# Transformer block with latent attention, retention heads and squared-ReLU feed-forward

A Trainium2 kernel in Tile, and a series of changes to it. Each change is traced through the code, then its result is given.

Weight blocks are loaded into three `raw` tiles and split into a rounded part and a remainder, for which `wsp` has five slots each, so that three TensorE products per pair accumulate in PSUM. Each call of `unit()` advances every generator in `side` by one `next` and splits up to two more weight pieces, which interleaves attention steps with projection matmuls. `ret_proj` goes over eight weight pairs; those in `RET_SEVEN` use seven block products, whose separate sums lie in four `wk` banks until `ret_gather` combines them. `lhl`, `att` and `xm` follow each other in the one slot of the pool `mid`. Semaphores are derived from the accesses to tiles, so the order in which the generators issue their work decides what each access sees.

## The inputs

The reference program's inputs, by name, type and shape:

~~~text
x: float32 [1, 256, 2048]
positions: int32 [1, 256]
w_in: float32 [1, 2048, 5440]
q_norm_g: float32 [1, 768]
w_uq: float32 [1, 768, 1536]
kv_norm_g: float32 [1, 512]
w_uk: float32 [1, 512, 1024]
w_uv: float32 [1, 512, 1024]
ret_gn_g: float32 [1, 1024]
w_out: float32 [1, 2048, 2048]
ln1_g: float32 [1, 2048]
ln1_b: float32 [1, 2048]
w_up: float32 [1, 2048, 8192]
w_down: float32 [1, 8192, 2048]
ln2_g: float32 [1, 2048]
ln2_b: float32 [1, 2048]
~~~

## The kernel

This version passes the check below. Parts that the changes do not touch are left out, as marked.

~~~python
from contextlib import ExitStack
import numpy as np
import concourse.bass as bass
import concourse.tile as tile
from concourse import mybir
from concourse._compat import with_exitstack
F32 = mybir.dt.float32
F32R = mybir.dt.float32r
I32 = mybir.dt.int32
AF = mybir.ActivationFunctionType
ALU = mybir.AluOpType
P = 128
D = 2048
S = 256
KT = D // P
CHUNK = 64
H = 8
EPS = 1e-5
ALPHA = 2.0 ** 0.25
ROPE_BASE = 10000.0
SCALE = float(192.0 ** -0.5)
NMLA = 1344
MAGIC = 12582912.0
TWO_PI = 6.283185307179586
# ... lines 25 to 28 left out
HALF_PI = 1.5707963267948966
PI_LO = 3.1415925
NRAW = 3
ORDER = (tuple(range(16)), (14, 15, 11, 12, 13) + tuple(range(11)))
SEVEN = ((4, 7, 9, 12, 14, 17, 19, 22, 25, 27), (2, 4, 7, 9, 12, 14, 17, 19, 22))
STORED = (12, 9, 22, 25, 4, 7)
SEVEN_PARTS = ('s0', 's1', 'w0', 's2', 'w2', 's3', 'w1', 'w3')
X1_AT = ((1, 2), 16)
UP_STEP = 1
FIRST_SUMS = (3, 5, 6)
LATE_AT = 5
UP_HOLD = 1
HOLD_STEP = 0
UP_WAIT = 1
RET_SEVEN = ((), (1, 2, 4, 5), (), ())
RET_ROWS = (14, 12, 6, 4)
RET_FREE_AT = 3
RET_SUMS_AT = 4
UP_PAIRS = (2, 3, 5, 6)
UP_SEVEN = ((), (3, 5)) + 6 * (UP_PAIRS,)
NHELD = 4
STAGE_AT = 24
NSLOT = 5
X_AFTER = {0: (1, 1), 1: (2, 2), 3: (4, 4), 6: (8, 4), 10: (12, 4)}
class Cols:
    def __init__(self, pieces, width):
        self.pieces = pieces
        self.width = width
    def __getitem__(self, key):
        i, a = divmod(key[1].start, self.width)
        return self.pieces[i][:, a:a + key[1].stop - key[1].start]
class Job:
    def __init__(self, load, pieces, slotted):
# ... lines 62 to 65 left out
        self.left = None
        self.seven = False
        self.held = False
        self.hi = []
# ... lines 70 to 93 left out
):
    nc = tc.nc
    ctx.enter_context(tc.manual_schedule())
    stat = ctx.enter_context(tc.tile_pool(name="stat", bufs=2))
    const = ctx.enter_context(tc.tile_pool(name="const", bufs=1))
    slab = ctx.enter_context(tc.tile_pool(name="slab", bufs=3))
    mid = ctx.enter_context(tc.tile_pool(name="mid", bufs=1))
    wraw = ctx.enter_context(tc.tile_pool(name="wraw", bufs=NRAW))
    wsp = ctx.enter_context(tc.tile_pool(name="wsp", bufs=NSLOT))
    work_cm = tc.tile_pool(name="work", bufs=1)
    work = work_cm.__enter__()
    psum = ctx.enter_context(tc.tile_pool(name="psum", bufs=4, space=bass.MemoryType.PSUM))
    def acc(name):
        return psum.tile([P, 512], F32, tag="acc", name=name)
    def bank(name):
        return psum.tile([P, 512], F32, tag="wk", name=name)
    jobs = []
    holders = []
    state = {"dma": 0, "job": 0, "unit": 0}
    def load_ahead(upto):
        raws = sum(j.raw_user for j in jobs[:upto]) + NRAW
        while state["dma"] < len(jobs):
            job = jobs[state["dma"]]
            if job.raw_user and sum(j.raw_user for j in jobs[:state["dma"] + 1]) > raws:
                break
            job.load()
            state["dma"] += 1
    def left(job):
        if job.left is None:
            job.left = list(range(len(job.pieces)))
            if job.slots is None:
                job.slots = [i if job.slotted else None for i in job.left]
        return job.left
    def next_piece(force):
        while state["job"] < len(jobs) and not left(jobs[state["job"]]):
            state["job"] += 1
        if state["job"] == len(jobs):
            return False
        job = jobs[state["job"]]
        if job.held:
            return False
        load_ahead(state["job"])
        i = job.left[0]
        if job.slots[i] is not None and not force and len(holders) >= NSLOT and not holders[-NSLOT][0]:
            loose = [p for p in job.left if job.slots[p] is None]
            if not loose:
                return False
            i = loose[0]
# ... lines 142 to 146 left out
    def use(job, n=None):
        while any(n is None or i < n for i in left(job)):
            next_piece(True)
        return Cols(job.hi, job.width), Cols(job.lo, job.width)
    def use_slot(job, w):
        while any(job.slots[i] == w for i in left(job)):
            next_piece(True)
    def free(job, pieces=None):
        for i, f in enumerate(job.free):
            if pieces is None or i in pieces:
                f[0] = True
    def raw_tile(job, name):
        job.raw = wraw.tile([P, 2048], F32, tag="raw", name=name)
        return job.raw
    def weights(src, n, name, into=None, width=1024, cuts=None):
        job = Job(None, [], into is None)
        job.width = width
        spans = list(zip(cuts, cuts[1:])) if cuts else [(0, n)]
        def load():
            raw = raw_tile(job, f"raw_{name}")
            for i, (a, b) in enumerate(spans):
                (nc.scalar if name == "mla0" and i == 0 else nc.sync).dma_start(raw[:, a:b], src[:, a:b])
        def piece(i):
            a, m = i * width, min(width, n - i * width)
            if into is None:
                hi = wsp.tile([P, 1024], F32R, tag="hi", name=f"hi_{name}_{i}")
                lo = wsp.tile([P, 1024], F32R, tag="lo", name=f"lo_{name}_{i}")
            else:
                hi, lo = into(i)
            job.hi.append(hi)
            job.lo.append(lo)
            for o, e in spans if cuts else ((a, a + m),):
                o, e = max(o, a) - a, min(e, a + m) - a
                if o < e:
                    r = job.raw[:, a + o:a + e]
                    nc.scalar.copy(hi[:, o:e], r)
                    nc.vector.tensor_sub(lo[:, o:e], r, hi[:, o:e].bitcast(F32))
        job.load = load
        job.pieces = [lambda i=i: piece(i) for i in range((n + width - 1) // width)]
        job.free = [[False] for _ in job.pieces]
        jobs.append(job)
        return job
# ... lines 189 to 194 left out
    side = []
    def unit(pieces=2):
        state["unit"] += 1
        for g in list(side):
            if next(g, "end") == "end":
                side.remove(g)
        for _ in range(pieces):
            if not next_piece(False):
                break
    xhl = slab.tile([P, KT, 512], F32R, tag="slab", name="xhl")
    ml = slab.tile([P, 8192], F32, tag="slab", name="ml")
    xraw = ml[:, 0:KT * S]
    mix = slab.tile([P, KT, 512], F32R, tag="slab", name="mix")
    def x_job(k0, n):
        def load(job):
            nc.sync.dma_start(xraw[:, k0 * S:(k0 + n) * S], x_t[:, k0 * S:(k0 + n) * S])
        def piece():
            v = xraw[:, k0 * S:(k0 + n) * S].rearrange("p (k t) -> p k t", k=n)
            nc.vector.tensor_copy(xhl[:, k0:k0 + n, 0:S], v)
            nc.vector.tensor_sub(xhl[:, k0:k0 + n, S:], v, xhl[:, k0:k0 + n, 0:S].bitcast(F32))
        other(load, [piece]).raw_user = False
    ident = const.tile([P, P], F32, name="ident")
    mask = const.tile([P, P], F32, name="mask")
    invf = const.tile([P, 96], F32, name="invf")
    gn = const.tile([P, 50], F32, name="gn")
    mhalf = const.tile([P, 4], F32, name="mhalf")
    pos_i = const.tile([P, 2], I32, name="pos_i")
    pos_f = const.tile([P, 2], F32, name="pos_f")
    cos = const.tile([P, 2, 96], F32, name="cos")
    sin = const.tile([P, 2, 96], F32, name="sin")
    warm = const.tile([P, P], F32, name="warm")
    identr = const.tile([P, P], F32R, name="identr")
    def constants():
# ... lines 228 to 234 left out
        ang = work.tile([P, 2, 96], F32, tag="q2", name="ang", bufs=2)
        kk = work.tile([P, 2, 96], F32, tag="t2", name="kk")
# ... lines 237 to 251 left out
    def rsqrt_eps(dst, src, n):
        t = stat.tile([P, 4], F32, tag="rs", name="rs")
        nc.vector.tensor_scalar(t[:, :n], src, EPS, None, op0=ALU.add)
        nc.gpsimd.tensor_tensor(dst, t[:, :n], mhalf[:, :n], op=ALU.pow)
    def rot(dst1, dst2, raw, cs, sn, n, w):
# ... lines 257 to 259 left out
        t = work.tile([P, 512], F32, tag="t2", name="t2")
# ... lines 261 to 264 left out
        nc.vector.tensor_add(dst2, v[:, n:2 * n], t[:, 0:n])
    def xstat(accs, steps, widths, first, last, tb, banks=None):
        for i, (hl, kt, hi, lo, off) in enumerate(steps):
            h = hl[:, kt, tb * P:(tb + 1) * P]
            l = hl[:, kt, S + tb * P:S + (tb + 1) * P]
            for x_part, w_part, fst, lst in ((h, hi, True, False), (h, lo, False, False), (l, hi, False, True)):
                a = off
                for j, w in enumerate(widths):
                    if banks is None or j in banks:
                        nc.tensor.matmul(accs[j][:, :w], x_part, w_part[:, a:a + w],
                                         start=first and fst and i == 0,
                                         stop=last and lst and i == len(steps) - 1)
                    a += w
# ... lines 278 to 285 left out
    def weights_pair(name, load, half, columns, sums=None, seven=False, into=None):
        job = Job(None, [], into is None or None in into)
        def shaped(t, like):
            return t if len(like.shape) == 2 else t.rearrange("p (f c) -> p f c", c=P)
        def split(i, src, n=1024):
            if into is None or into[i] is None:
                hi = wsp.tile([P, 1024], F32R, tag="hi", name=f"hi_{name}_{i}")
                lo = wsp.tile([P, 1024], F32R, tag="lo", name=f"lo_{name}_{i}")
            else:
                o = into[i] * 2048
                hi, lo = extra["sx"][:, o:o + 1024], extra["sx"][:, o + 1024:o + 2048]
            job.hi[i] = hi
            job.lo[i] = lo
            h, l = shaped(hi[:, 0:n], src), shaped(lo[:, 0:n], src)
            nc.scalar.copy(h, src)
            nc.vector.tensor_sub(l, src, h.bitcast(F32))
        def token_part():
            if sums:
                job.rest = sums()
        def first():
            a, b, t13 = columns(job, extra["t13"])
            nc.vector.tensor_sub(t13, a, b)
            if sums:
                job.rest()
        def second():
            b12, b22 = half(job, 0, 4, 8), half(job, 1, 4, 8)
            nc.vector.tensor_sub(b12, b22, shaped(extra["t13"][:, 0:512], b22))
        def third():
            b21 = half(job, 1, 0, 4)
            nc.vector.tensor_sub(shaped(extra["t4"], b21), b21, half(job, 0, 4, 8))
        job.load = lambda: load(job)
        job.seven = seven
        if not seven:
            job.pieces = [lambda e=e: split(e, half(job, e, 0, 8)) for e in range(2)]
            job.slots = [e if into is None or into[e] is None else None for e in range(2)]
        else:
            parts = {"s0": token_part, "s1": first, "s2": second, "s3": third,
                     "w0": lambda: split(0, half(job, 1, 0, 8)), "w1": lambda: split(1, half(job, 0, 0, 8)),
                     "w2": lambda: split(2, extra["t13"]), "w3": lambda: split(3, extra["t4"], 512)}
            job.pieces = [parts[p] for p in SEVEN_PARTS]
            job.slots = [int(p[1]) if p[0] == "w" else None for p in SEVEN_PARTS]
        job.hi, job.lo = [None] * 4, [None] * 4
        job.free = [[False] for _ in range(4 if seven else 2)]
        jobs.append(job)
        return job
    def sums_view(t):
        return t.rearrange("p (i h c) -> p i h c", i=4, h=2)
    def seven_products(job, x, k, sums, cb, mb, first, last, done=None):
        for a, w, o, pb, alone in ((("x", 1, 0), 0, 0, cb[0][0], False), (("s", 3), 0, 512, cb[0][1], False),
                                   (("s", 0), 2, 0, mb[2], True), (("s", 2), 2, 512, mb[3], True),
                                   (("x", 0, 0), 1, 0, mb[0], True), (("s", 1), 1, 512, mb[1], True),
                                   (("x", 1, 1), 3, 0, cb[1][0], False)):
            use_slot(job, w)
            if a[0] == "x":
                h, l = (x[:, k + a[1], i * S + a[2] * P:i * S + (a[2] + 1) * P] for i in range(2))
            else:
                h, l = (sums[:, a[1], i] for i in range(2))
            hi, lo = job.hi[w][:, o:o + 512], job.lo[w][:, o:o + 512]
            for x_part, w_part, fst, lst in ((h, hi, True, False), (h, lo, False, False), (l, hi, False, True)):
                nc.tensor.matmul(pb, x_part, w_part, start=alone and first and fst, stop=alone and last and lst)
            if o or w == 3:
                free(job, (w,))
                if done and w == 1:
                    side.append(done)
                unit()
    x_job(0, 1)
    j_mla, j_ret, j_out = [], [], []
    for k in range(KT):
        j_mla.append(weights(w_mla[k], NMLA, f"mla{k}", cuts=(0, 512, 1024, NMLA) if k < 2 else None))
        if k in X_AFTER:
            x_job(*X_AFTER[k])
    def half_pair(name, src, seven):
        def load(job):
            nc.sync.dma_start(raw_tile(job, f"raw_{name}"), src)
        def half(job, e, i, j):
            return job.raw[:, e * 1024 + i * P:e * 1024 + j * P]
        def columns(job, t):
            return (job.raw.rearrange("p (e j c) -> p e j c", e=2, j=2)[:, :, 1],
                    job.raw[:, 0:1024].rearrange("p (j c) -> p j c", j=2), t.rearrange("p (j c) -> p j c", j=2))
        return weights_pair(name, load, half, columns, None, seven)
    def ret_jobs(c):
        j_ret.append([half_pair(f"ret{c}_{kp}", w_ret[c, kp], kp in RET_SEVEN[c]) for kp in range(KT // 2)])
        for kp in RET_SEVEN[c][:1]:
            j_ret[c][kp].held = True
    ret_pairs = sorted({kp for some in RET_SEVEN for kp in some})
    def ret_sums(kp):
        k = RET_ROWS[ret_pairs.index(kp)]
        return sums_view(mix[:, k:k + 2].rearrange("p k t -> p (k t)"))
    def ret_token_sums():
        for kp in ret_pairs:
            st = work.tile([P, 4, P], F32, tag="qk", name="st", bufs=2)
            r0, r1 = (xraw[:, k * S:(k + 1) * S] for k in (2 * kp, 2 * kp + 1))
            v = ret_sums(kp)
            nc.vector.tensor_add(st[:, 0], r0[:, P:], r1[:, P:])
            nc.vector.tensor_sub(st[:, 2], r0[:, 0:P], r0[:, P:])
            nc.vector.tensor_sub(st[:, 1], st[:, 0], r0[:, 0:P])
            nc.vector.tensor_sub(st[:, 3], r1[:, 0:P], st[:, 1])
            yield
            nc.scalar.copy(v[:, :, 0], st)
            yield
            nc.vector.tensor_sub(v[:, :, 1], st, v[:, :, 0].bitcast(F32))
# ... lines 387 to 393 left out
    def staged_out(i):
        def into(j):
            if i == 0:
                t = work.tile([P, 2048], F32R, tag="big", name=f"wsx{j}", bufs=2)
                return t[:, 0:1024], t[:, 1024:2048]
            if "out" not in staged:
                staged["out"] = slab.tile([P, 8192], F32R, tag="slab", name="wst")
            o = (2 * i - 2 + j) * 2048
            return staged["out"][:, o:o + 1024], staged["out"][:, o + 1024:o + 2048]
        return into
    for half in range(2):
        row = []
        for i in range(KT // 2):
            kp = (i + H // 2) % (KT // 2)
            n = i - (KT // 2 - 3)
            row.append(weights(w_out[half, kp], 2048, f"wo{half}{kp}",
                               into=staged_out(n) if half and n >= 0 else None))
        j_out.append(row)
    norm_rows = {}
    def row_job(i):
        def load(job):
            norm_rows[i] = raw_tile(job, f"row{i}")
            nc.sync.dma_start(norm_rows[i], ln_rows[i:i + 1].partition_broadcast(P))
        other(load, [])
    def x1_job(half):
        a = half * 1024
        rows = []
        def load(job):
            rows.append(raw_tile(job, f"x1row{half}"))
            for i in range(2):
                nc.sync.dma_start(rows[0][:, i * 1024:(i + 1) * 1024],
                                  ln_rows[i:i + 1, a:a + 1024].partition_broadcast(P))
        def piece(i, tb):
            c = xt[:, tb, a:a + 1024]
            op = nc.vector.tensor_mul if i == 0 else nc.vector.tensor_add
            op(c, c, rows[0][:, i * 1024:(i + 1) * 1024])
        other(load, [lambda i=i, tb=tb: piece(i, tb) for i in range(2) for tb in range(2)])
    def up_pair(b, kp):
        def load(job):
            raw = raw_tile(job, f"raw_wu{b}_{kp}")
            nc.sync.dma_start(raw.rearrange("p (f c) -> p f c", f=8),
                              w_up[8 * b:8 * b + 8, :, kp * 256:(kp + 1) * 256].rearrange("f p c -> p f c"))
        def half(job, e, i, j):
            return job.raw.rearrange("p (f e c) -> p f e c", f=8, e=2)[:, i:j, e]
        def columns(job, t):
            v = job.raw.rearrange("p (f e c) -> p f e c", f=8, e=2)
            return (v[:, 4:8].rearrange("p f e c -> p e f c"), v[:, :, 0].rearrange("p (j f) c -> p j f c", j=2),
                    t.rearrange("p (j f c) -> p j f c", j=2, c=P))
        return weights_pair(f"wu{b}_{kp}", load, half, columns, None, kp in UP_SEVEN[b])
    def down_pair(p, pair, into=None, seven=None):
        def load(job):
            raw = raw_tile(job, f"raw_wd{p}_{pair}")
            nc.sync.dma_start(raw.rearrange("p (e c) -> p e c", e=2),
                              w_down[2 * pair:2 * pair + 2, :, p * 1024:(p + 1) * 1024].rearrange("e p c -> p e c"))
        def half(job, e, i, j):
            return job.raw[:, e * 1024 + i * P:e * 1024 + j * P]
        def sums():
            k = 2 * pair
            r0, r1 = (rr[k // 32][:, k % 32 + e] for e in range(2))
            st = spare_flat[:, seven * 512:(seven + 1) * 512].rearrange("p (i c) -> p i c", i=4)
            return token_sums(r0, r1, st, sums_of(seven, pair))
        def columns(job, t):
            return (job.raw.rearrange("p (e j c) -> p e j c", e=2, j=2)[:, :, 1],
                    job.raw[:, 0:1024].rearrange("p (j c) -> p j c", j=2), t.rearrange("p (j c) -> p j c", j=2))
        return weights_pair(f"wd{p}_{pair}", load, half, columns, None if seven is None or p == 1 and pair in STORED else sums, seven is not None, into)
    def sums_of(q, pair):
        q = 2 + STORED.index(pair) if pair in STORED else q
        return sums_view(extra["sx"][:, q * 1024:(q + 1) * 1024])
    NFT = 8
# ... lines 463 to 490 left out
    MW = (512, 512, 320)
# ... lines 492 to 525 left out
    lhl = mid.tile([P, 10, 512], F32R, tag="mid", name="lhl")
    def latent_norm():
        mvs = []
        for tb in range(2):
            st = stat.tile([P, 5, 6], F32, tag="st", name="st")
            for g in range(5):
                nc.vector.bn_stats(st[:, g], lat[:, tb, g * 256:(g + 1) * 256])
            rot(kz[:, tb, 0, 0:32].unsqueeze(1), kz[:, tb, 0, 32:64].unsqueeze(1),
                lat[:, tb, 1280:1344], cos[:, tb, 64:96], sin[:, tb, 64:96], 1, 32)
            nc.vector.tensor_copy(kz[:, tb, 1, 64:128], kz[:, tb, 0, 0:64])
            mv = stat.tile([P, 2, 2], F32, tag="mv", name="mv")
            nc.vector.bn_aggr(mv[:, 0], st[:, 0:3])
            nc.vector.bn_aggr(mv[:, 1], st[:, 3:5])
            mvs.append(mv)
            yield
        rss = []
        for tb in range(2):
            mv = mvs[tb]
            ms = stat.tile([P, 2], F32, tag="ms", name="ms")
            nc.vector.tensor_mul(ms, mv[:, :, 0], mv[:, :, 0])
            nc.vector.tensor_add(ms, ms, mv[:, :, 1])
            rs = stat.tile([P, 2], F32, tag="rstd2", name="rstd2")
            rsqrt_eps(rs, ms, 2)
            rss.append(rs)
        yield
        for tb in range(2):
            for a, b, i in ((0, 768, 0), (768, 1280, 1)):
                nc.vector.tensor_scalar(lat[:, tb, a:b], lat[:, tb, a:b], rss[tb][:, i:i + 1], None, op0=ALU.mult)
        yield
        pk = bank("pk")
        for c in range(2):
            for tb in range(2):
                nc.tensor.transpose(pk[:, c * S + tb * P:c * S + (tb + 1) * P], kz[:, tb, c], ident)
        nc.scalar.copy(krT, pk.rearrange("p (c t) -> p c t", c=2))
        yield
        for kp in range(5):
            pt = bank(f"lt{kp}")
            for j in range(2):
                for tb in range(2):
                    nc.tensor.transpose(pt[:, j * S + tb * P: j * S + (tb + 1) * P],
                                        lat[:, tb, (2 * kp + j) * P:(2 * kp + j + 1) * P], ident)
            for j in range(2):
                k = 2 * kp + j
                g = gn[:, GQ + k:GQ + k + 1]
                nc.scalar.activation(lhl[:, k, 0:S], pt[:, j * S:(j + 1) * S], AF.Copy, scale=g)
                nc.vector.scalar_tensor_tensor(lhl[:, k, S:], pt[:, j * S:(j + 1) * S], g,
                                               lhl[:, k, 0:S].bitcast(F32), op0=ALU.mult, op1=ALU.subtract)
            yield
    side.append(latent_norm())
    def ret_proj(c, attn):
        ac = [[acc(f"r{c}_{tb}{j}") for j in range(2)] for tb in range(2)]
        pre = []
        mb = None
        seven = RET_SEVEN[c]
        for kp in range(KT // 2):
            job = j_ret[c][kp]
            if kp in seven:
                if mb is None:
                    mb = [bank(f"rs{c}_{j}") for j in range(4)]
                seven_products(job, xhl, 2 * kp, ret_sums(kp), ac, mb, kp == seven[0], kp == seven[-1],
                               ret_gather(c, mb, pre) if kp == seven[-1] else None)
                continue
            for tb in range(2):
                hi, lo = use(job)
                steps = [(xhl, 2 * kp + j, hi, lo, j * 1024) for j in range(2)]
                xstat(ac[tb], steps, (512, 512), kp == 0, kp == KT // 2 - 1, tb)
                if tb == 1:
                    free(job)
                if tb == 0 and kp == KT // 2 - 1:
                    side.insert(0, attn(c, ac, pre))
                unit()
    def ret_gather(c, mb, pre):
        p1, p6, p5, p7 = mb
        raws = [work.tile([P, 512], F32, tag="q2", name="qkr", bufs=2) for _ in range(2)]
        vg = work.tile([P, 2, 512], F32, tag="vg", name="vg")
        pre += [raws, vg]
        nc.scalar.copy(raws[0], p1)
        yield
        nc.vector.tensor_add(raws[1], raws[0], p6)
        nc.vector.tensor_add(vg[:, 0], raws[1], p5)
        yield
        nc.vector.tensor_add(raws[1], raws[1], p7)
        nc.vector.tensor_add(vg[:, 1], raws[1], p5)
        pre.append(True)
        yield
        if c == 1:
            side.append(mla_heads())
    def ret_attn(c, ac, pre):
        dc = ml[:, 7680:8192].rearrange("p (h q) -> p h q", h=2)
        nc.sync.dma_start(dc, dec[:, 2 * c:2 * c + 2])
        qk = []
        while RET_SEVEN[c] and len(pre) < 3:
            yield
        if not pre:
            pre = ([work.tile([P, 512], F32, tag="q2", name="qkr", bufs=2) for _ in range(2)],
                   work.tile([P, 2, 512], F32, tag="vg", name="vg"))
        raws, vg = pre[:2]
        def take(tb):
            if RET_SEVEN[c]:
                nc.vector.tensor_add(raws[tb], raws[tb], ac[tb][0])
                nc.vector.tensor_add(vg[:, tb], vg[:, tb], ac[tb][1])
            else:
                nc.scalar.copy(raws[tb], ac[tb][0])
                nc.scalar.copy(vg[:, tb], ac[tb][1])
        def turn(tb):
            o = work.tile([P, 4, 2, 64], F32, tag="qk", name="qk", bufs=2)
            rot(o[:, :, 0], o[:, :, 1], raws[tb], cos[:, tb, 0:64], sin[:, tb, 0:64], 4, 64)
            qk.append(o)
        take(0)
        yield
        if RET_SEVEN[c]:
            take(1)
            turn(0)
# ... lines 639 to 643 left out
        yield
        sg = vg[:, :, 256:512]
        nc.scalar.activation(sg, sg, AF.Silu)
        yield
        yield
        qkT, sTs = [], []
        def transposes(j):
            pt = bank(f"pt{c}{j}")
            for i in range(2):
                for tb in range(2):
                    nc.tensor.transpose(pt[:, i * S + tb * P:i * S + (tb + 1) * P],
                                        qk[tb][:, 2 * i + j].rearrange("p a w -> p (a w)"), ident)
            t = work.tile([P, 512], F32, tag="q2", name="qkT", bufs=2)
            nc.scalar.copy(t, pt)
            qkT.append(t)
        def scores(j):
            t = qkT[j]
            ps = bank(f"ps{c}{j}")
            nc.tensor.matmul(ps[:, 0:256], t[:, 256:384], t[:, 0:256], start=True, stop=True)
            nc.tensor.matmul(ps[:, 256:384], t[:, 384:512], t[:, 128:256], start=True, stop=True)
            sT = work.tile([P, 384], F32, tag="at", name="sT", bufs=2)
            nc.vector.tensor_mul(sT[:, 0:256], ps[:, 0:256], dc[:, j])
            nc.vector.tensor_mul(sT[:, 256:384], ps[:, 256:384], dc[:, j, 0:128])
            sTs.append(sT)
        def values(j, po):
            sT = sTs[j]
            o0 = po[:, j * P:(j + 1) * P]
            o1 = po[:, S + j * P:S + (j + 1) * P]
            v0 = vg[:, 0, j * P:(j + 1) * P]
            v1 = vg[:, 1, j * P:(j + 1) * P]
            nc.tensor.matmul(o0, sT[:, 0:128], v0, start=True, stop=True)
            nc.tensor.matmul(o1, sT[:, 128:256], v0, start=True, stop=False)
            nc.tensor.matmul(o1, sT[:, 256:384], v1, start=False, stop=True)
        transposes(0)
        yield
        transposes(1)
        scores(0)
        yield
        scores(1)
        po = bank(f"po{c}")
# ... lines 684 to 686 left out
        st = stat.tile([P, 5, 6], F32, tag="st", name="st")
        mv = stat.tile([P, 4, 2], F32, tag="mv4", name="mv4")
# ... lines 689 to 692 left out
        rs = stat.tile([P, 4], F32, tag="rstd4", name="rstd4")
        rsqrt_eps(rs, mv[:, :, 1], 4)
        yield
        on = work.tile([P, 2, 256], F32, tag="t2", name="on")
        for g in range(4):
            tb, j = divmod(g, 2)
            nc.vector.tensor_scalar(on[:, tb, j * P:(j + 1) * P], po[:, g * P:(g + 1) * P],
                                    mv[:, g, 0:1], rs[:, g:g + 1], op0=ALU.subtract, op1=ALU.mult)
        nc.vector.tensor_mul(on, on, sg)
        yield
        yield
        pt = bank(f"pm{c}")
        for j in range(2):
            for tb in range(2):
                nc.tensor.transpose(pt[:, j * S + tb * P:j * S + (tb + 1) * P],
                                    on[:, tb, j * P:(j + 1) * P], ident)
        for j in range(2):
            k = 2 * c + j
# ... lines 711 to 715 left out
    def q_rope(pq):
# ... lines 717 to 724 left out
        for gp in range(2):
            pt = bank(f"pqt{gp}")
            for j in range(2):
                for tb in range(2):
                    g = 2 * gp + j
                    nc.tensor.transpose(pt[:, j * S + tb * P:j * S + (tb + 1) * P],
                                        rqo[:, tb, 2 * g:2 * g + 2].rearrange("p a b w -> p (a b w)"), ident)
            nc.scalar.copy(qrT[:, 2 * gp:2 * gp + 2], pt.rearrange("p (g t) -> p g t", g=2))
# ... lines 733 to 743 left out
    for g in range(2):
        hi, lo = use(j_uv[g])
        for tb in range(2):
# ... lines 747 to 751 left out
            if tb == 1:
                free(j_uv[g])
            unit()
    def wstat_hi(pb, hl, k0, ks, hi, off, first, last=False):
        for i in ks:
            a = off + i * P
            nc.tensor.matmul(pb, hi[:, a:a + P], hl[:, k0 + i], start=first and i == ks[0],
                             stop=last and i == ks[-1])
    def wstat_lo(pb, hl, k0, ks, lo, off, last):
        for i in ks:
            a = off + i * P
            nc.tensor.matmul(pb[:, 0:S], lo[:, a:a + P], hl[:, k0 + i, 0:S], start=False,
                             stop=last and i == ks[-1])
    extra["t13"] = work.tile([P, 1024], F32, tag="t13", name="rt13")
    for h in range(H):
        hi, lo = use(j_qk[h])
        if h == RET_FREE_AT:
            extra["t4"] = work.tile([P, 512], F32, tag="qk", name="rt4", bufs=2)
            j_ret[1][RET_SEVEN[1][0]].held = False
        parts = [(dst, k0, n, off, bank(f"pu{h}_{k0}")) for dst, k0, n, off in ((qnT, 0, 6, 0), (knT, 6, 4, 768))]
        for dst, k0, n, off, pb in parts:
            wstat_hi(pb, lhl, k0, range(n), hi, off, True)
        for dst, k0, n, off, pb in parts:
            wstat_lo(pb, lhl, k0, range(n), lo, off, True)
            nc.scalar.copy(dst[:, h], pb[:, S:])
            nc.vector.tensor_add(dst[:, h], dst[:, h], pb[:, 0:S])
        free(j_qk[h])
        unit()
    att = mid.tile([P, 4, 384], F32, tag="mid", name="att")
    def mla_attn(h):
        ps = bank(f"pms{h}")
        kr = krT[:, h % 2]
        for tb, lo_, hi_ in ((0, 0, 128), (1, 128, 384)):
            n = hi_ - lo_
            q = slice(tb * P, (tb + 1) * P)
            nc.tensor.matmul(ps[:, lo_:hi_], qnT[:, h, q], knT[:, h, 0:n], start=True, stop=False)
            nc.tensor.matmul(ps[:, lo_:hi_], qrT[:, h // 2, q], kr[:, 0:n], start=False, stop=True)
        sm = att[:, h % 2]
        diag = ps.rearrange("p (b c) -> p b c", c=P)[:, 0:3:2]
        nc.vector.tensor_add(diag, diag, mask.unsqueeze(1).broadcast_to([P, 2, P]))
        mx = stat.tile([P, 2], F32, tag="mx", name="mx")
        nc.vector.reduce_max(mx[:, 0:1], ps[:, 0:128], axis=mybir.AxisListType.X)
        nc.vector.reduce_max(mx[:, 1:2], ps[:, 128:384], axis=mybir.AxisListType.X)
        nc.vector.tensor_scalar(mx, mx, -SCALE, None, op0=ALU.mult)
        yield
        sums = stat.tile([P, 2], F32, tag="sums", name="sums")
        nc.scalar.activation(sm[:, 0:128], ps[:, 0:128], AF.Exp, bias=mx[:, 0:1], scale=SCALE,
                             accum_out=sums[:, 0:1])
        nc.scalar.activation(sm[:, 128:384], ps[:, 128:384], AF.Exp, bias=mx[:, 1:2], scale=SCALE,
                             accum_out=sums[:, 1:2])
        nc.vector.reciprocal(sums, sums)
        nc.vector.tensor_scalar(sm[:, 0:128], sm[:, 0:128], sums[:, 0:1], None, op0=ALU.mult)
        nc.vector.tensor_scalar(sm[:, 128:384], sm[:, 128:384], sums[:, 1:2], None, op0=ALU.mult)
        yield
        yield
        pt = bank(f"pmt{h}")
        for i in range(3):
            nc.tensor.transpose(pt[:, i * P:(i + 1) * P], sm[:, i * P:(i + 1) * P], ident)
        pT = att[:, 2 + h % 2]
        nc.scalar.copy(pT, pt[:, 0:384])
        yield
        po = bank(f"pmo{h}")
        nc.tensor.matmul(po[:, 0:256], vv[:, 0, h * P:(h + 1) * P], pT[:, 0:256], start=True, stop=False)
        nc.tensor.matmul(po[:, 128:256], vv[:, 1, h * P:(h + 1) * P], pT[:, 256:384], start=False, stop=True)
        nc.scalar.copy(mix[:, H + h, 0:S], po[:, 0:S])
        nc.vector.tensor_sub(mix[:, H + h, S:], po[:, 0:S], mix[:, H + h, 0:S].bitcast(F32))
    def mla_heads():
        for h in range(H):
            yield from mla_attn(h)
    for c in range(1, 4):
        ret_proj(c, ret_attn)
    xm = mid.tile([P, 5120], F32, tag="mid", name="xm")
    xt = xm[:, 0:2 * D].rearrange("p (b c) -> p b c", b=2)
    spare_flat = xm[:, 2 * D:]
    spare = spare_flat.rearrange("p (b i c) -> p b i c", b=2, i=4)
    nc.sync.dma_start(xt, x)
    st1 = [stat.tile([P, 4, 6], F32, tag=f"ln{tb}", name=f"ln{tb}", bufs=1) for tb in range(2)]
    def residual(tb, j, pb, st, scaled=False):
        c = xt[:, tb, j * 512:(j + 1) * 512]
        if scaled:
            nc.vector.tensor_add(c, c, pb)
        else:
            nc.vector.scalar_tensor_tensor(c, c, ALPHA, pb, op0=ALU.mult, op1=ALU.add)
        nc.vector.bn_stats(st[:, j], c)
    def out_steps(half, i):
        kp = (i + H // 2) % (KT // 2)
        hi, lo = use(j_out[half][i])
        return [(mix, 2 * kp + j, hi, lo, j * 1024) for j in range(2)]
    for half in range(2):
        ao = [[acc(f"o{half}{tb}{j}") for j in range(2)] for tb in range(2)]
        for i in range(KT // 2 - 3 * half):
            if half == 1 and i == 0:
                assert not side
                work_cm.__exit__(None, None, None)
                work = ctx.enter_context(tc.tile_pool(name="work2", bufs=1))
            steps = out_steps(half, i)
            for tb in range(2):
                xstat(ao[tb], steps, (512, 512), i == 0, half == 0 and i == KT // 2 - 1, tb)
                if half == 0 and i == KT // 2 - 1:
                    for j in range(2):
                        residual(tb, j, ao[tb][j], st1[tb])
                if tb == 1:
                    free(j_out[half][i])
                unit()
    mvs, rss = [None] * 2, [None] * 2
    def stats(tb, st):
        mvs[tb] = stat.tile([P, 2], F32, tag="lnmv", name="lnmv")
        nc.vector.bn_aggr(mvs[tb], st)
        rss[tb] = stat.tile([P, 1], F32, tag="lnrs", name="lnrs")
        rsqrt_eps(rss[tb], mvs[tb][:, 1:2], 1)
    w_staged = []
    for i in range(3):
        w_staged += out_steps(1, KT // 2 - 3 + i)
    x1hl = slab.tile([P, KT, 512], F32R, tag="slab", name="x1hl")
    pts = {}
    xf = work.tile([P, 2, 4, P], F32, tag="xf", name="xf")
    def full(k):
        return (spare if k % 16 < 8 else xf)[:, k // 4 % 2, k % 4]
    def fulls(ks):
        return (spare if ks[0] < 8 else xf)[:, ks[0] // 4 % 2, ks[0] % 4:ks[0] % 4 + len(ks)]
    def n_norm(tb, ks):
        c = xt[:, tb, ks[0] * P:(ks[-1] + 1) * P]
        nc.vector.tensor_scalar(c, c, mvs[tb][:, 0:1], rss[tb], op0=ALU.subtract, op1=ALU.mult)
# ... lines 875 to 886 left out
    def n_hi(tb, ks):
        nc.scalar.copy(x1hl[:, ks[0]:ks[-1] + 1, tb * P:(tb + 1) * P], fulls(ks))
    def n_lo(tb, ks):
        k = slice(ks[0], ks[-1] + 1)
        nc.vector.tensor_sub(x1hl[:, k, S + tb * P:S + (tb + 1) * P], fulls(ks),
                             x1hl[:, k, tb * P:(tb + 1) * P].bitcast(F32))
    NSPLIT = 2
# ... lines 894 to 905 left out
    def up_lo(ks, fts=range(NSPLIT)):
        for ft in fts:
            hi, lo = use(j_up[ft], (ks[-1] + 8) // 8)
            for k in ks:
                nc.tensor.matmul(first_pb[ft][:, 0:S], lo[:, k * P:(k + 1) * P], x1hl[:, k, 0:S],
                                 start=False, stop=k == KT - 1)
    def out_bank(tb, j, part=slice(0, 6), last=True):
        xstat(ao[tb], w_staged[part], (512, 512), False, last, tb, banks=(j,))
    out_bank(0, 0)
# ... lines 915 to 994 left out
    rr = [slab.tile([P, 32, S], F32, tag="slab", name=f"rr{i}") for i in range(2)]
    ut = work.tile([P, 512], F32, tag="ut", name="ut")
    def up_evac(ft, pb):
        t = ut[:, ft % 2 * S:(ft % 2 + 1) * S]
        r = rr[ft // 32][:, ft % 32]
# ... lines 1000 to 1003 left out
    def r_split(b, keep=None):
        if keep is None:
            t = work.tile([P, 4, 512], F32R, tag="big", name="rhl", bufs=2)
# ... lines 1007 to 1015 left out
    extra["t13"] = work.tile([P, 1024], F32, tag="xf", name="t13")
    extra["t4"] = ut
    up_sums = []
    for i in range(2):
        t = work.tile([P, 2048], F32R, tag="big", name=f"us{i}", bufs=2)
# ... lines 1021 to 1034 left out
    for ft in range(NSPLIT, NFT):
        hi, lo = use(j_up[ft])
        if ft > NSPLIT:
            pb = acc(f"up{ft}") if ft % 2 else bank(f"up{ft}")
        else:
            pb = first_pb[ft]
        for p in range(ft == NSPLIT, 2):
            ks = range(8 * p, 8 * p + 8)
            if p == 0:
                wstat_hi(pb, x1hl, 0, ks, hi, 0, True)
            wstat_lo(pb, x1hl, 0, ks, lo, 0, False)
            if p == 1:
                wstat_hi(pb, x1hl, 0, ks, hi, 0, False, True)
            free(j_up[ft], (p,))
            if p == 1:
                up_evac(ft, pb)
                if rest:
                    rest.pop()()
                if 0 <= ft - 3 < 3:
                    pair_sums(UP_PAIRS.index(FIRST_SUMS[ft - 3]))
            unit()
    gathered = [rr[1][:, 24 + 2 * i:26 + 2 * i].rearrange("p f t -> p (f t)") for i in range(4)]
    def pair_products(job, x, k, cb, first, last, done=None):
        for e in range(2):
            use_slot(job, e)
            hi, lo = Cols(job.hi, 1024), Cols(job.lo, 1024)
            for tb in range(2):
                xstat(cb[tb], [(x, k + e, hi, lo, e * 1024)], (512, 512), first and e == 0, last and e == 1, tb)
                if tb == 1:
                    free(job, (e,))
                elif done and e == 1:
                    side.append(done)
                unit()
    def up_gather(mb):
        g = gathered
        nc.scalar.copy(g[0], mb[0])
        nc.scalar.copy(g[1], mb[1])
        yield
        nc.vector.tensor_add(g[1], g[1], g[0])
        nc.scalar.copy(g[3], mb[2])
        nc.scalar.copy(g[2], mb[3])
        yield
        nc.vector.tensor_add(g[2], g[2], g[1])
        nc.vector.tensor_add(g[1], g[1], g[3])
        yield
        nc.vector.tensor_add(g[3], g[3], g[2])
    def up_finish(b, cb, tag, seven):
        r = rr[b // 4][:, b % 4 * 8:b % 4 * 8 + 8]
        own = r.rearrange("p f t -> p (f t)")
        for i in range(4):
            g, pb = gathered[i], cb[i // 2][i % 2]
            if not seven:
                nc.scalar.copy(g, pb)
            elif b < 7:
                c = own[:, i * 512:(i + 1) * 512]
                nc.scalar.copy(c, pb)
                nc.vector.tensor_add(g, g, c)
            else:
                nc.vector.tensor_add(g, g, pb)
            if i == HOLD_STEP and b < 7:
                j_block[b + 1][UP_HOLD].held = False
# ... lines 1096 to 1099 left out
        def back(i):
            c = r[:, i % 2 * 4:i % 2 * 4 + 4, i // 2 * P:(i // 2 + 1) * P]
            nc.scalar.activation(c, pts[i].rearrange("p (f t) -> p f t", f=4), AF.Relu)
            nc.scalar.activation(c, c, AF.Square)
# ... lines 1104 to 1137 left out
    extra["sx"] = slab.tile([P, 8192], F32R, tag="slab", name="sx")
    j_down[0][pairs[0][SEVEN[0][0]]].held = False
    st2 = [stat.tile([P, 4, 6], F32, tag=f"ln{tb}", name=f"lm{tb}", bufs=1) for tb in range(2)]
    u, v = spare_flat[:, 0:512], spare_flat[:, 512:]
    def col(tb, j):
        return xt[:, tb, j * 512:(j + 1) * 512]
    def add_sums(p, mb):
        p1, p6, p5, p7 = mb
        def plus(j, tb, src):
            c = col(tb, 2 * p + j)
            nc.vector.scalar_tensor_tensor(c, c, ALPHA, src, op0=ALU.mult, op1=ALU.add)
# ... lines 1149 to 1161 left out
        if p == 1:
# ... lines 1163 to 1165 left out
            xb = work.tile([P, 2, 512], F32R, tag="xf", name="xb")
# ... lines 1167 to 1205 left out
    g2, b2 = norm_rows[2], norm_rows[3]
    def down_bank(tb, j, part=slice(0, 8)):
        xstat(cb[tb], w_staged[part], (512, 512), False, part.stop == 8, tb, banks=(j,))
    def finish(tb, a, b):
# ... lines 1210 to 1214 left out
    def centred(tb, j, src):
        cs = slice(j * 512, (j + 1) * 512)
        nc.vector.scalar_tensor_tensor(xt[:, tb, cs], src, mvs[tb][:, 0:1], g2[:, cs],
                                       op0=ALU.subtract, op1=ALU.mult)
    def gain(j):
        nc.vector.tensor_mul(col(1, j), col(1, j), g2[:, j * 512:(j + 1) * 512])
# ... lines 1221 to 1238 left out
    nm = stat.tile([P, 1], F32, tag="lnnm", name="lnnm")
# ... lines 1240 to 1313 left out
_ORDER = ["x", "x_t", "pos", "w_mla", "w_ret", "w_qk", "w_qr", "w_uv", "w_out", "w_up", "w_down",
          "gains", "ln_rows", "dec", "small"]
def kernel(**inputs):
# ... lines 1317 to 1321 left out
    for name in _ORDER:
        arr = r[name]
        arrays[f"in_{name}"] = arr
        args.append(nc.dram_tensor(f"in_{name}", arr.shape, mybir.dt.from_np(arr.dtype), kind="ExternalInput").ap())
    args.append(nc.dram_tensor("out_0", (S, D), F32, kind="ExternalOutput").ap())
# ... lines 1327 to 1331 left out
~~~

## The check

Each version is built for the chip and then run in the instruction-level simulator with its race detector on. The run must end, and the outputs must be finite and agree with the reference within bounds. A version can fail by a data race (a PSUM bank conflict among them), a semaphore race, a deadlock, NaN or inf, wrong values, a read of memory that it has not written, or a refusal by the build. The simulator fills memory that was never written with NaN and refuses most reads of bytes that still belong to an earlier tile. Tile gives a tile its slot at its first write; tiles of one tag take their slots in the order in which the code first writes them, while other ready work may be reordered; a deadlock over slots is found when the kernel is built.

## Change 1, to the kernel above

~~~diff
--- before.py
+++ after.py
@@ -605,8 +605,8 @@
         nc.vector.tensor_add(vg[:, 0], raws[1], p5)
         yield
         nc.vector.tensor_add(raws[1], raws[1], p7)
+        yield
         nc.vector.tensor_add(vg[:, 1], raws[1], p5)
-        pre.append(True)
         yield
         if c == 1:
             side.append(mla_heads())
@@ -614,12 +614,10 @@
         dc = ml[:, 7680:8192].rearrange("p (h q) -> p h q", h=2)
         nc.sync.dma_start(dc, dec[:, 2 * c:2 * c + 2])
         qk = []
-        while RET_SEVEN[c] and len(pre) < 3:
-            yield
         if not pre:
             pre = ([work.tile([P, 512], F32, tag="q2", name="qkr", bufs=2) for _ in range(2)],
                    work.tile([P, 2, 512], F32, tag="vg", name="vg"))
-        raws, vg = pre[:2]
+        raws, vg = pre
         def take(tb):
             if RET_SEVEN[c]:
                 nc.vector.tensor_add(raws[tb], raws[tb], ac[tb][0])
~~~

The change drops the `pre.append(True)` flag and the loop in `ret_attn` that waits on it, and puts a `yield` between the last two adds of `ret_gather`. Two things are to be checked: whether `ret_gather` has written `raws[1]` and `vg[:, 1]` before `take(1)` adds to them, and whether `mla_heads`, queued one step later, makes its last access to `att` before `xm` takes the `mid` slot.

Pair 5 ends `RET_SEVEN[1]`, so `side.append(done)` comes at its `w == 1` product. The two `unit()` calls left in that pair take steps 1 and 2 of `ret_gather`, which write `raws[0]`, then `raws[1]` and `vg[:, 0]`. Pair 6 has two units: step 3 adds `p7` to `raws[1]`, step 4 writes `vg[:, 1]`. `ret_attn` is inserted only at pair 7, where the `tb == 0` unit reaches `take(0)` and the `tb == 1` unit `take(1)`. Step 4 is two units ahead of `take(1)`, and `raws, vg = pre` unpacks the two entries of step 1.

Step 5 falls in the `tb == 0` unit of pair 7 and appends `mla_heads`. That unit loops over a copy, `list(side)`, so the first call comes at `tb == 1`. Four yields in each of eight heads make 33 calls, the last issuing head 7's `po` matmuls on `pT`. The units left are 1 + 16 + 16 = 33, all before `nc.sync.dma_start(xt, x)`, so `att` is done before `xm`'s first write.

Verdict: it passes the check.

Result: the version passed the check.

## Change 2, on top of change 1

~~~diff
--- before.py
+++ after.py
@@ -40,8 +40,8 @@
 UP_HOLD = 1
 HOLD_STEP = 0
 UP_WAIT = 1
-RET_SEVEN = ((), (1, 2, 4, 5), (), ())
-RET_ROWS = (14, 12, 6, 4)
+RET_SEVEN = ((), (1, 3, 4, 6), (), ())
+RET_ROWS = (14, 12, 6, 4, 10, 8)
 RET_FREE_AT = 3
 RET_SUMS_AT = 4
 UP_PAIRS = (2, 3, 5, 6)
~~~

The change moves the seven-product pairs of the `c == 1` projection from 1, 2, 4, 5 to 1, 3, 4, 6 and lengthens `RET_ROWS` to six entries. Two things are to be checked: whether `mla_heads` makes its last access to `att` before `xm` takes the `mid` slot, and whether `ret_gather` has written `vg[:, 1]` before `take(1)` in `ret_attn` adds to it.

`mla_heads` takes 33 calls: four yields in each of eight heads, then head 7's `po`. With pair 6 last, `ret_gather` takes steps 1 and 2 in pair 6, 3 and 4 in pair 7, and step 5, which appends `mla_heads`, in the first unit of `c == 2`. That leaves 15 + 16 = 31 calls before `nc.sync.dma_start(xt, x)`; the other two come in the two output units of `i == 0`. `load_ahead` has issued that job's load before, so the DMA into `xm` only waits until `att` is released.

In pair 7 `side.insert(0, attn(c, ac, pre))` puts `ret_attn` in front of `ret_gather`. The `tb == 0` unit does `take(0)`, then step 3, which adds `p7` to `raws[1]`. The `tb == 1` unit begins with `take(1)`, which reads `vg[:, 1]`; its first writer is step 4, second in that same unit. The tag `vg` has one slot, shared with the tile that `ret_attn` makes where `pre` is empty, so the add reads bytes that still belong to that earlier tile.

Verdict: it reads memory that it has not written, or goes out of bounds.

Result: the version read memory that it had not written, or went out of bounds.

~~~text
RuntimeError: Attempt to read data for sbuf tensor vg_1847 (id: 303) accessed memory that's potentially conflicting with
  - vg_1029 (line 619, id: 171)
~~~

## Change 3, on top of change 1

~~~diff
--- before.py
+++ after.py
@@ -40,8 +40,8 @@
 UP_HOLD = 1
 HOLD_STEP = 0
 UP_WAIT = 1
-RET_SEVEN = ((), (1, 2, 4, 5), (), ())
-RET_ROWS = (14, 12, 6, 4)
+RET_SEVEN = ((), (1, 3, 4, 6), (), ())
+RET_ROWS = (14, 12, 6, 4, 10, 8)
 RET_FREE_AT = 3
 RET_SUMS_AT = 4
 UP_PAIRS = (2, 3, 5, 6)
@@ -605,8 +605,8 @@
         nc.vector.tensor_add(vg[:, 0], raws[1], p5)
         yield
         nc.vector.tensor_add(raws[1], raws[1], p7)
-        yield
         nc.vector.tensor_add(vg[:, 1], raws[1], p5)
+        pre.append(True)
         yield
         if c == 1:
             side.append(mla_heads())
~~~

The change moves the seven-product pairs to 1, 3, 4, 6, extends `RET_ROWS`, and puts the last two adds of `ret_gather` back into one step followed by `pre.append(True)`. Two things are to be checked: whether `raws[1]` and `vg[:, 1]` are complete before `take(1)` adds to them, and whether `mla_heads` makes its last access to `att` before `xm` takes the `mid` slot.

Pair 6 now ends `RET_SEVEN[1]`; its last two units take steps 1 and 2 of `ret_gather`, so `pre` has two entries when pair 7 begins. The `tb == 0` unit steps `ret_attn` first, inserted at index 0: `raws, vg = pre` unpacks two entries and `take(0)` touches `raws[0]` and `vg[:, 0]`, both written. Step 3, next in that unit, finishes `raws[1]`, writes `vg[:, 1]` and then appends `True`. `take(1)` comes one unit later.

Step 4, at `tb == 1`, appends `mla_heads`, whose 33 calls meet 16 + 16 = 32 units before `nc.sync.dma_start(xt, x)`. Only head 7's `po` matmuls on `pT` remain, in the first output unit. In front of them stand the `tb == 0` products of `i == 0`; the last unit of `c == 3` already called `load_ahead` for that weight job, and nothing reads `xt` until `residual` at the eighth step. That `po` needs nothing issued behind the DMA into `xm`, so `att` is released and the DMA proceeds.

Verdict: it passes the check.

Result: the version passed the check.

## Change 4, to the kernel above

~~~diff
--- before.py
+++ after.py
@@ -40,8 +40,10 @@
 UP_HOLD = 1
 HOLD_STEP = 0
 UP_WAIT = 1
-RET_SEVEN = ((), (1, 2, 4, 5), (), ())
-RET_ROWS = (14, 12, 6, 4)
+RET_SEVEN = ((), (1, 2, 4, 5), (5, 6), (5, 6))
+SUMS_KEPT = ((), (14, 12, 6, 4), (6, 4), (6, 14))
+RET_LEAD = ((3, 0), (4, 1))
+OUT_ORDER = ((0, 1, 2, 4, 5, 6, 7, 3), (4, 5, 6, 7, 0, 1, 2, 3))
 RET_FREE_AT = 3
 RET_SUMS_AT = 4
 UP_PAIRS = (2, 3, 5, 6)
@@ -109,7 +111,7 @@
         return psum.tile([P, 512], F32, tag="wk", name=name)
     jobs = []
     holders = []
-    state = {"dma": 0, "job": 0, "unit": 0}
+    state = {"dma": 0, "job": 0, "unit": 0, "pause": 0}
     def load_ahead(upto):
         raws = sum(j.raw_user for j in jobs[:upto]) + NRAW
         while state["dma"] < len(jobs):
@@ -365,11 +367,11 @@
         return weights_pair(name, load, half, columns, None, seven)
     def ret_jobs(c):
         j_ret.append([half_pair(f"ret{c}_{kp}", w_ret[c, kp], kp in RET_SEVEN[c]) for kp in range(KT // 2)])
-        for kp in RET_SEVEN[c][:1]:
+        for kp in RET_SEVEN[c][:1] if c == 1 else ():
             j_ret[c][kp].held = True
-    ret_pairs = sorted({kp for some in RET_SEVEN for kp in some})
+    ret_pairs = {kp: k for c in range(4) for kp, k in zip(RET_SEVEN[c], SUMS_KEPT[c])}
     def ret_sums(kp):
-        k = RET_ROWS[ret_pairs.index(kp)]
+        k = ret_pairs[kp]
         return sums_view(mix[:, k:k + 2].rearrange("p k t -> p (k t)"))
     def ret_token_sums():
         for kp in ret_pairs:
@@ -404,7 +406,7 @@
     for half in range(2):
         row = []
         for i in range(KT // 2):
-            kp = (i + H // 2) % (KT // 2)
+            kp = OUT_ORDER[half][i]
             n = i - (KT // 2 - 3)
             row.append(weights(w_out[half, kp], 2048, f"wo{half}{kp}",
                                into=staged_out(n) if half and n >= 0 else None))
@@ -572,6 +574,9 @@
                                                lhl[:, k, 0:S].bitcast(F32), op0=ALU.mult, op1=ALU.subtract)
             yield
     side.append(latent_norm())
+    def pause(level):
+        while state["pause"] >= level:
+            yield
     def ret_proj(c, attn):
         ac = [[acc(f"r{c}_{tb}{j}") for j in range(2)] for tb in range(2)]
         pre = []
@@ -588,6 +593,9 @@
             for tb in range(2):
                 hi, lo = use(job)
                 steps = [(xhl, 2 * kp + j, hi, lo, j * 1024) for j in range(2)]
+                for level in range(2):
+                    if c > 1 and seven and (seven[0] - 5 + RET_LEAD[level][0], RET_LEAD[level][1]) == (kp, tb):
+                        state["pause"] = level + 1
                 xstat(ac[tb], steps, (512, 512), kp == 0, kp == KT // 2 - 1, tb)
                 if tb == 1:
                     free(job)
@@ -596,8 +604,12 @@
                 unit()
     def ret_gather(c, mb, pre):
         p1, p6, p5, p7 = mb
-        raws = [work.tile([P, 512], F32, tag="q2", name="qkr", bufs=2) for _ in range(2)]
-        vg = work.tile([P, 2, 512], F32, tag="vg", name="vg")
+        if c == 1:
+            raws = [work.tile([P, 512], F32, tag="q2", name="qkr", bufs=2) for _ in range(2)]
+            vg = work.tile([P, 2, 512], F32, tag="vg", name="vg")
+        else:
+            kept = extra["kept"].rearrange("p (a b c) -> p a b c", a=2, b=2)
+            raws, vg = [kept[:, 0, 0], kept[:, 0, 1]], kept[:, 1]
         pre += [raws, vg]
         nc.scalar.copy(raws[0], p1)
         yield
@@ -607,6 +619,7 @@
         nc.vector.tensor_add(raws[1], raws[1], p7)
         nc.vector.tensor_add(vg[:, 1], raws[1], p5)
         pre.append(True)
+        state["pause"] = 0
         yield
         if c == 1:
             side.append(mla_heads())
@@ -616,14 +629,15 @@
         qk = []
         while RET_SEVEN[c] and len(pre) < 3:
             yield
-        if not pre:
+        part = pre
+        if c != 1:
             pre = ([work.tile([P, 512], F32, tag="q2", name="qkr", bufs=2) for _ in range(2)],
                    work.tile([P, 2, 512], F32, tag="vg", name="vg"))
         raws, vg = pre[:2]
         def take(tb):
             if RET_SEVEN[c]:
-                nc.vector.tensor_add(raws[tb], raws[tb], ac[tb][0])
-                nc.vector.tensor_add(vg[:, tb], vg[:, tb], ac[tb][1])
+                nc.vector.tensor_add(raws[tb], part[0][tb], ac[tb][0])
+                nc.vector.tensor_add(vg[:, tb], part[1][:, tb], ac[tb][1])
             else:
                 nc.scalar.copy(raws[tb], ac[tb][0])
                 nc.scalar.copy(vg[:, tb], ac[tb][1])
@@ -674,6 +688,7 @@
             nc.tensor.matmul(o0, sT[:, 0:128], v0, start=True, stop=True)
             nc.tensor.matmul(o1, sT[:, 128:256], v0, start=True, stop=False)
             nc.tensor.matmul(o1, sT[:, 256:384], v1, start=False, stop=True)
+        yield from pause(1)
         transposes(0)
         yield
         transposes(1)
@@ -701,6 +716,7 @@
         nc.vector.tensor_mul(on, on, sg)
         yield
         yield
+        yield from pause(1)
         pt = bank(f"pm{c}")
         for j in range(2):
             for tb in range(2):
@@ -777,8 +793,11 @@
             nc.vector.tensor_add(dst[:, h], dst[:, h], pb[:, 0:S])
         free(j_qk[h])
         unit()
-    att = mid.tile([P, 4, 384], F32, tag="mid", name="att")
+    att_all = mid.tile([P, 4096], F32, tag="mid", name="att")
+    att = att_all[:, 0:1536].rearrange("p (a c) -> p a c", a=4)
+    extra["kept"] = att_all[:, 1536:3584]
     def mla_attn(h):
+        yield from pause(1)
         ps = bank(f"pms{h}")
         kr = krT[:, h % 2]
         for tb, lo_, hi_ in ((0, 0, 128), (1, 128, 384)):
@@ -804,12 +823,14 @@
         nc.vector.tensor_scalar(sm[:, 128:384], sm[:, 128:384], sums[:, 1:2], None, op0=ALU.mult)
         yield
         yield
+        yield from pause(2)
         pt = bank(f"pmt{h}")
         for i in range(3):
             nc.tensor.transpose(pt[:, i * P:(i + 1) * P], sm[:, i * P:(i + 1) * P], ident)
         pT = att[:, 2 + h % 2]
         nc.scalar.copy(pT, pt[:, 0:384])
         yield
+        yield from pause(2)
         po = bank(f"pmo{h}")
         nc.tensor.matmul(po[:, 0:256], vv[:, 0, h * P:(h + 1) * P], pT[:, 0:256], start=True, stop=False)
         nc.tensor.matmul(po[:, 128:256], vv[:, 1, h * P:(h + 1) * P], pT[:, 256:384], start=False, stop=True)
@@ -820,6 +841,7 @@
             yield from mla_attn(h)
     for c in range(1, 4):
         ret_proj(c, ret_attn)
+        extra["t4"] = att_all[:, 3584:4096]
     xm = mid.tile([P, 5120], F32, tag="mid", name="xm")
     xt = xm[:, 0:2 * D].rearrange("p (b c) -> p b c", b=2)
     spare_flat = xm[:, 2 * D:]
@@ -834,7 +856,7 @@
             nc.vector.scalar_tensor_tensor(c, c, ALPHA, pb, op0=ALU.mult, op1=ALU.add)
         nc.vector.bn_stats(st[:, j], c)
     def out_steps(half, i):
-        kp = (i + H // 2) % (KT // 2)
+        kp = OUT_ORDER[half][i]
         hi, lo = use(j_out[half][i])
         return [(mix, 2 * kp + j, hi, lo, j * 1024) for j in range(2)]
     for half in range(2):
~~~

The change adds seven-product pairs to ret projections 2 and 3, with partial results in `extra["kept"]`, pauses for side generators and a new output order. Two things are to be checked: whether each pair's sums stay intact in the `mix` rows given by `ret_pairs` until `seven_products` reads them, and whether the paused `mla_heads` finishes with `att` before `xm` takes the `mid` slot.

`ret_pairs` is one dict over all `c`, so later entries win: 1:14, 2:12, 4:6, 5:6, 6:14. `ret_token_sums` writes pair 5 over pair 4 in rows 6 and 7, and pair 6 over pair 1 in rows 14 and 15. Where that comes before `c == 1` reads them it gives wrong values, but the slots are settled earlier, at the build.

`mla_heads` ends heads 0 and 1 by pair 3 of `c == 2`, then stops at `pause(1)` until `ret_gather`, behind it in `side`, clears the pause in pair 7. In `c == 3` heads 2 and 3 end likewise, and head 4 begins in the last unit. Sixteen calls remain, for the first output half.

`nc.sync.dma_start(xt, x)` waits for `att`. Five `wsp` slots and `NRAW = 3` bound the loads ahead, so that of `i == 5` sits behind it on sync, where the sequencer holds the wait (the Trainium skill, DMA: Bandwidth & Descriptors). Under `tc.manual_schedule()` TensorE takes matmuls in program order: head 7's stand behind those of `i == 5`, and `att` is released only after head 7.

Verdict: it deadlocks.

Result: the version deadlocked.

~~~text
DeadlockException: Deadlock detected!
Tile xm_2792 (needed by I-2793, InstDMACopy from kernel.py::849) is waiting for a slot of tag 'mid' of pool 'mid' (bufs=1); all of that tag's slots are held by att_1577.
If the tiles on a line above must be live at the same time, raise bufs= for their tag or give some of them another tag.
  line 1349, in kernel: with tile.TileContext(nc) as tc:
~~~

## Change 5, to the kernel above

~~~diff
--- before.py
+++ after.py
@@ -818,6 +818,8 @@
     def mla_heads():
         for h in range(H):
             yield from mla_attn(h)
+            yield
+    side.append(mla_heads())
     for c in range(1, 4):
         ret_proj(c, ret_attn)
     xm = mid.tile([P, 5120], F32, tag="mid", name="xm")
@@ -1065,6 +1067,24 @@
                 elif done and e == 1:
                     side.append(done)
                 unit()
+    def seven_products(job, x, k, sums, cb, mb, first, last, done=None):
+        for a, w, o, pb, alone in ((("x", 1, 0), 0, 0, cb[0][0], False), (("s", 3), 0, 512, cb[0][1], False),
+                                   (("s", 0), 2, 0, mb[2], True), (("s", 2), 2, 512, mb[3], True),
+                                   (("x", 0, 0), 1, 0, mb[0], True), (("s", 1), 1, 512, mb[1], True),
+                                   (("x", 1, 1), 3, 0, cb[1][0], False)):
+            use_slot(job, w)
+            if a[0] == "x":
+                h, l = (x[:, k + a[1], i * S + a[2] * P:i * S + (a[2] + 1) * P] for i in range(2))
+            else:
+                h, l = (sums[:, a[1], i] for i in range(2))
+            hi, lo = job.hi[w][:, o:o + 512], job.lo[w][:, o:o + 512]
+            for x_part, w_part, fst, lst in ((h, hi, True, False), (h, lo, False, False), (l, hi, False, True)):
+                nc.tensor.matmul(pb, x_part, w_part, start=alone and first and fst, stop=alone and last and lst)
+            if o or w == 3:
+                free(job, (w,))
+                if done and w == 1:
+                    side.append(done)
+                unit()
     def up_gather(mb):
         g = gathered
         nc.scalar.copy(g[0], mb[0])
~~~

The change queues `mla_heads` before the `ret_proj` loop beside the append in `ret_gather`, adds a `yield` after each head, and repeats the definition of `seven_products`. Two things are to be checked: whether each head's `sm` and `pT` in `att` stay intact until that head has read them, and whether every queued `mla_heads` finishes with `att` before `xm` takes the `mid` slot.

`side` holds two copies of `mla_heads`, the second starting 22 units later. With the new `yield` a head takes five calls, so the first copy is four heads and two calls ahead. Where the second writes `sm`, the first has transposed the same half earlier in that unit, so `att` stays intact.

The second copy's last read of `pT` is unit 62, against 56 units before `xm`. It falls at output step `i == 2`, whose load `load_ahead` has issued, so the DMA into `xm` can wait.

The tag `wk` has four slots. Head 0 takes `pms0` in pair 0. In pair 1 `mb[2]` and `mb[3]` are written, then `pmt0`; then `mb[0]` and `mb[1]` take the slots that `pms0` and `pmt0` leave. The unit after makes the fifth call, whose `po` matmul needs a fifth bank. The four are released by `ret_gather`, which is queued only at pair 5's `w == 1` product. `tc.manual_schedule()` keeps TensorE's matmuls in the order written, so pair 5's products stand behind `po`, and `po` waits for them.

Verdict: it deadlocks.

Result: the version deadlocked.

~~~text
DeadlockException: Deadlock detected!
Tile pmo0_1663 (needed by I-1664, InstMatmult from kernel.py::814) is waiting for a slot of tag 'wk' of pool 'psum' (bufs=4); all of that tag's slots are held by rs1_0_1625, rs1_1_1626, rs1_2_1627, rs1_3_1628.
Tile raw_ret1_5_1707 (needed by I-1708, InstDMACopy from kernel.py::359) is waiting for a slot of tag 'raw' of pool 'wraw' (bufs=3); all of that tag's slots are held by raw_ret1_2_1501, raw_ret1_3_1537, raw_ret1_4_1639.
If the tiles on a line above must be live at the same time, raise bufs= for their tag or give some of them another tag.
  line 1347, in kernel: with tile.TileContext(nc) as tc:
~~~
